# A change to a kernel

A Trainium2 kernel in raw Bass. Each change is traced through the code before it is run; then its result is given, and at the end why.

## The inputs

From the reference program:

~~~python
D_MODEL = 1024
BATCH = 1
SEQ = 1024
DEPTH = 1
N_ATTN_HEADS = 8
HEAD_DIM = 64
ATTN_WIDTH = N_ATTN_HEADS * HEAD_DIM
CONV_GROUPS = 8
CONV_WIDTH = 512
CONV_K = 3
D_FF = 4 * D_MODEL
PLE_DIM = 256
Q_BLOCK = 128
EPS = 1e-6
SPLIT_SIZES = (ATTN_WIDTH, ATTN_WIDTH, ATTN_WIDTH, CONV_WIDTH, CONV_WIDTH, CONV_WIDTH, D_MODEL, D_MODEL)
SPLIT_POINTS = tuple(int(v) for v in np.cumsum(SPLIT_SIZES)[:-1])
D_IN = sum(SPLIT_SIZES)
NSA_HEADS = 8
NSA_KV = 2
NSA_REP = NSA_HEADS // NSA_KV
RWKV_HEADS = 8
NSA_WIDTH = NSA_HEADS * HEAD_DIM
RWKV_WIDTH = RWKV_HEADS * HEAD_DIM
MIX_WIDTH = NSA_WIDTH + RWKV_WIDTH
KV_WIDTH = NSA_KV * HEAD_DIM
ROPE_DIM = HEAD_DIM // 4
ROPE_THETA = 500000.0
CMP_BLOCK = 32
CMP_STRIDE = 16
CMP_HIDDEN = 256
SEL_BLOCK = 64
SEL_TOPK = 8
WINDOW = 512
DECAY_RANK = 64
ICLR_RANK = 64
RWKV_SHIFT_WIDTH = 3 * RWKV_WIDTH + DECAY_RANK + ICLR_RANK
IN_WIDTH = sum(IN_SIZES)
SCALE = HEAD_DIM ** -0.5
RMS_EPS = 1e-6
GN_EPS = 64e-5
NEG_INF = -1e30
def setup_inputs(seed=0):
    out = dict(first_inputs(seed))
    for name, value in second_inputs(seed + 1).items():
        if name != "x":
            out[name + "_2"] = value
    return out
def setup_inputs(seed=0):
    import zlib
    import numpy as np
    out = dict(_drawn_inputs(seed))
    spreads = {}
    factors = {'g_ple': 8.0,
     'cmp_pos_k_2': 8.0,
     'cmp_w1_k_2': 6.308,
     'cmp_w2_k_2': 6.256,
     'cmp_pos_v_2': 8.0,
     'decay_up_2': 8.0,
     'k_k_2': 8.0,
     'k_a_2': 4.018,
     'gn_w_2': 4.798,
     'gn_b_2': 8.0}
    for name, (base, spread) in spreads.items():
        noise = np.random.default_rng([zlib.crc32(name.encode()), seed]).standard_normal(out[name].shape)
        drawn = base * np.exp(spread * noise) if base else spread * noise
        out[name] = __import__('jax').numpy.asarray(drawn.astype(out[name].dtype))
    for name, factor in factors.items():
        out[name] = (out[name] * factor).astype(out[name].dtype)
    return out
~~~

## The kernel

This version passes the check below. Parts that the changes do not touch are left out, as marked.

~~~python
import numpy as np
from contextlib import ExitStack
import concourse.bass as bass
from concourse import mybir
F32 = mybir.dt.float32
F32R = mybir.dt.float32r
ALU = mybir.AluOpType
ACT = mybir.ActivationFunctionType
AX = mybir.AxisListType.X
class Shared:
    def __init__(self, nc=None, io=None, ps=None, sem=None, view=None, data=None, sums=0, gates=0):
        self.nc, self.io, self.ps = nc, io, ps
        self.sem, self.view, self.data = sem, view, data
        self.sums, self.gates = sums, gates
P = 128
S = 1024
D = 1024
KT = D // P
HALF = 512
# ... lines 20 to 25 left out
SLOT = 2048
VG = 256 + 24
RING = 3
# ... lines 29 to 85 left out
ORDER, START = weight_order()
XT_AT = 0
HT_AT = 8192
RING_AT = 16384
CA_AT = RING_AT + RING * SLOT
CP_AT = CA_AT + 1024
DA_AT = CP_AT + 3072
ARENA = 53192
DA = ARENA - DA_AT
HI_AT = DA - 2 * SLOT
# ... lines 96 to 107 left out
class Count:
    def __init__(self, sem):
        self.sem, self.n = sem, 0
    def inc(self, ins):
        ins.then_inc(self.sem, 1)
        self.n += 1
        return self.n
def build(nc, io):
    with ExitStack() as ctx:
        gn_eps = ctx.enter_context(nc.sbuf_tensor("gn_eps", [P, 1], F32))[:, :]
        eps = ctx.enter_context(nc.sbuf_tensor("eps", [P, 1], F32))[:, :]
        base = -(-nc.sbuf_base // 64) * 64
        ps = ctx.enter_context(nc.psum_tensor("ps", [P, 8 * 512], F32))
        def sem(name):
            return ctx.enter_context(nc.semaphore(name))
# ... lines 123 to 134 left out
        def view(at, *shape):
            n = int(np.prod(shape))
            start, tensor = [(start, tensor) for start, end, tensor in areas if start <= at and at + n <= end][0]
            return shaped(tensor[:, at - start:at - start + n], shape)
# ... lines 139 to 143 left out
        def data(at, *shape):
            return view(DA_AT + at, *shape)
        k = Shared(nc=nc, io=io, ps=ps, sem=sem, view=view, data=data)
        k.part, k.data_part = part, lambda at, *shape: part(DA_AT + at, *shape)
        k.bank = lambda b, n=512: ps[:, b * 512:b * 512 + n]
# ... lines 149 to 152 left out
        k.used = {}
# ... lines 154 to 162 left out
        k.piece_used = []
# ... lines 164 to 168 left out
def load_weights(k, sp, last):
    for u in range(k.loaded, min(last, len(ORDER))):
        if u >= RING:
            used, value = k.used[u - RING]
            sp.wait_ge(used, value)
# ... lines 174 to 177 left out
class Tiles:
    def __init__(self, k, name, readers, banks=4):
        self.k, self.readers, self.banks = k, readers, banks
        self.filled = k.sem(f"{name}_filled")
        self.emptied = {r: k.sem(f"{name}_emptied_{r}") for r in ("a", "v") if r in readers}
        self.rank, seen = [], {"a": 0, "v": 0}
        for r in readers:
            seen[r] += 1
            self.rank.append(seen[r])
    def bank(self, n, width=512):
        return self.k.bank(n % self.banks, width)
# ... lines 189 to 191 left out
    def may_read(self, eng, n):
        eng.wait_ge(self.filled, n + 1)
    def read(self, ins, n):
        ins.then_inc(self.emptied[self.readers[n]], 1)
def norm_scratch(k):
    return (view_cp(k, 0), view_cp(k, 512)), view_cp(k, 1024), view_cp(k, 1536), view_cp(k, 2048), view_cp(k, 2560)
# ... lines 198 to 205 stand in the diff
        for n, pieces in enumerate(of_tile):
            for piece in pieces:
                if piece not in index:
                    index[piece] = self.base + len(self.what)
                    self.what.append(piece)
                self.last[index[piece]] = n
            self.of_tile.append([index[piece] for piece in pieces])
        for i in range(len(self.what)):
# ... lines 214 to 220 stand in the diff
    def whole(self, p):
        return self.k.view(self.at(p), SLOT // 2)
    def lo(self, p):
        return self.k.part(self.at(p), SLOT // 2)
    def may_split(self, p, n, limit):
        if p >= self.base + len(self.what) or n == 0 and p - self.base >= limit:
            return False
        if p - self.places >= self.base and self.last[p - self.places] >= n:
# ... lines 229 to 236 stand in the diff
            block_landed(self.k, eng, self.what[p - self.base][0])
            cast = eng.copy if eng is self.k.nc.scalar else eng.tensor_copy
            cast(self.hi(p), self.whole(p)).then_inc(self.k.hi_ready, 1)
            self.next += 1
    def lower_ahead(self, eng, n):
        end = self.lowered
        while self.may_split(end, n, self.places):
            end += 1
        self.lower(eng, end - self.base)
    def lower(self, g, upto=None):
        end = self.base + (len(self.what) if upto is None else upto)
        first, self.lowered = self.lowered, end
        for p in range(first, end):
            g.wait_ge(self.k.hi_ready, p + 1)
            g.tensor_tensor(self.lo(p), self.whole(p), self.hi(p).bitcast(F32), ALU.subtract).then_inc(self.k.lo_ready, 1)
    def ready(self, pe, n):
        pe.wait_ge(self.k.lo_ready, max(self.of_tile[n]) + 1)
def split_tile(k, v, hi, lo, whole):
    v.wait_ge(k.vec.sem, k.vec.inc(v.tensor_copy(hi, whole)))
    return v.tensor_tensor(lo, whole, hi.bitcast(F32), ALU.subtract)
def three_passes(pe, out, pairs):
    for i, ((ah, al), (bh, bl), wait) in enumerate(pairs):
# ... lines 259 to 278 left out
def input_phase(k):
# ... lines 280 to 284 left out
    sg = (k.data(20480, HALF), view_cp(k, 2560))
# ... lines 286 to 290 left out
    turned = [k.view(XT_AT + 7172, 512)] + [view_cp(k, 1024 + 512 * i) for i in range(3)]
    kept_gates = k.view(HT_AT, 2, 8, HALF)
    branches, yc_lo, o_lo = k.data_part(8192, 8, HALF), k.data_part(4096, 4, S), k.data_part(0, 4, S)
    sq, acc, root, rstd, _ = norm_scratch(k)
# ... lines 295 to 301 left out
    at = {d: n for n, d in enumerate(dense)}
    N = len(dense)
    TAIL = 4
    tiles = Tiles(k, "in", ["v" if s in ("cc", "cb") else "a" for _, s, _ in dense], banks=3)
# ... lines 306 to 314 left out
    pieces = Pieces(k, tiles.filled, [units_of(*d) for d in dense])
    for n, d in enumerate(dense):
        for unit, _ in units_of(*d):
# ... lines 318 to 322 left out
    last = [c == 0 for _, i, c in chunks]
# ... lines 324 to 330 left out
    sem = k.sem
# ... lines 332 to 335 left out
    k.kept = [sem(f"gates_kept{i}") for i in range(2)]
    gate_tiles = [d for d in dense if d[1] in ("ga", "gc") and at[d] < N - 2]
    z_ready, keep_ready, beta_ready, w_ready = sem("z_ready"), sem("keep_ready"), sem("beta_ready"), sem("weight_ready")
    turn_mm, turn_read, av_mm, o_read = sem("weight_turned"), sem("turned_read"), sem("values_done"), sem("o_read")
    conv_done = sem("conv_done")
    k.branch_ready, k.gates_in = sem("branches_split"), [sem(f"gates_in{i}") for i in range(5)]
    def rows(e):
        return slice(64 * e, 64 * e + 64)
# ... lines 344 to 609 left out
                    v.tensor_copy(ident_r, k.const("ident")).then_inc(const_ready, 1)
# ... lines 611 to 634 left out
def stream_phase(k):
# ... lines 636 to 644 left out
    sg = k.view(HT_AT, 2, 8, HALF)
# ... lines 646 to 651 left out
    sq, acc, root, rstd, tmp = norm_scratch(k)
# ... lines 653 to 665 left out
    plan = [(st, h, i, s, m) for st, h in stages for i, (s, m) in enumerate(parts[st])]
    at = {(st, h, s, m): n for n, (st, h, _, s, m) in enumerate(plan)}
# ... lines 668 to 694 left out
    for st, h, i, s, m in plan:
# ... lines 696 to 700 left out
        if (st, h, i) in residual_at:
            half, _, ts = residual_at[st, h, i]
# ... lines 703 to 706 left out
    for st, h, i, _, _ in plan:
        fresh += sum(by_vector for _, _, _, by_vector in squares_at[st, h, i])
        for half, t in gated_at.get((st, h, i), ()):
# ... lines 710 to 712 left out
    tiles = Tiles(k, "st", [reader(s, m) for _, _, _, s, m in plan])
    def unit(st, h, s, m):
        if st == "pp":
            return START["pp"]
        base = START[st, h]
# ... lines 718 to 726 left out
    pieces = Pieces(k, tiles.filled, [split_of(st, h, s, m) for st, h, _, s, m in plan])
    for n, (st, h, _, s, m) in enumerate(plan):
        for one, _ in split_of(st, h, s, m):
# ... lines 730 to 743 left out
    with nc.Block() as block:
# ... lines 745 to 896 left out
        def _(v):
# ... lines 898 to 915 left out
            def low(k_hi, lo, whole_, hi):
                v.wait_ge(k.act.sem, k_hi)
                return v.tensor_tensor(lo, whole_, hi.bitcast(F32), ALU.subtract)
# ... lines 919 to 922 left out
            for n, (st, h, i, s, m) in enumerate(plan):
# ... lines 924 to 940 left out
                if here in residual_at:
                    half, gain, ts = residual_at[here]
# ... lines 943 to 949 left out
                if here in normed_at:
                    half, gain, ts = normed_at[here]
# ... lines 952 to 961 left out
                if s in ("ya", "yc"):
# ... lines 963 to 967 left out
                    if s == "yc":
                        v.wait_ge(tiles.emptied["v"], tiles.rank[n])
                        v.tensor_tensor(mix[:, m], sg[:, 0, m], g, ALU.add).then_inc(mix_sum, 1)
# ... lines 971 to 978 left out
                elif s == "up":
                    low(ff_hi[h, m], ff[:, KT + m % 8], ff_whole[:, KT + m % 8], ff[:, m % 8]).then_inc(ff_ready, 1)
                if st == "mlp" and h == 1 and 61 <= i < 63:
                    low(p_cast[i - 61], p_lo[:, i - 61], p[:, i - 61], p_hi[:, i - 61]).then_inc(h_ready, 1)
                for half, t in gated_at.get(here, ()):
                    g, x = f[:, t], k.xT[:, t, cols(half)]
# ... lines 985 to 990 stand in the diff
    q2, qr = k.data(8192, 4, S), k.data(18688, 4, S)
    kc_vc, kskw = k.data(0, 2, S), k.data(2048, 2, S)
    vsvw, gl = k.data(4096, 2, nt, P), k.data(6144, nt, 3, 8)
    mixn = k.data(12544, 4, S)
# ... lines 995 to 1011 left out
    k.last, stay = k.view(CA_AT + 816, 13), k.view(CA_AT + 832, 13)
# ... lines 1013 to 1018 left out
    def rows(g):
        return slice(64 * g, 64 * g + 64)
# ... lines 1021 to 1030 left out
    N = len(items)
# ... lines 1032 to 1037 left out
        kind, t, _ = items[i]
# ... lines 1039 to 1076 left out
    sem = k.sem
    k.h1_in, k.evicted, first_mm = sem("h1_in"), sem("projection_out"), sem("scores_first")
    k.kept_before = 16 * 15
# ... lines 1080 to 1086 left out
    t_mm, t_copied = sem("turned"), {"a": sem("turned_copied_a"), "v": sem("turned_copied_v")}
# ... lines 1088 to 1092 left out
    woven = IN3_TILES
    W = len(woven)
# ... lines 1095 to 1097 left out
    def unit_of(s, m):
        if s == "gnsa":
            return (START["nsa"] + 3 * (m // 2), m % 2)
        base = START["in3", 0]
        return {"wdad": (base, 0), "k3": (base + 1 + m, 0), "r3": (base + 1 + m, 1),
                "v3": (base + 5 + m // 2, m % 2), "grwkv": (base + 7 + m // 2, m % 2)}[s]
    pieces = Pieces(k, in3.filled, [[unit_of(s, m)] for s, m in woven], places=2)
    for n, (s, m) in enumerate(woven):
# ... lines 1106 to 1111 stand in the diff
    total = KT * (W - BEFORE)
    for x, (i, c) in enumerate(slots):
        while done < total and done * len(slots) < total * (x + 2) and i >= free_at:
# ... lines 1115 to 1123 left out
    with nc.Block() as block:
        @block.sync
        def _(sp):
            for n in range(W):
# ... lines 1128 to 1132 left out
                sp.dma_start(io["raw_keep"][:, n * HALF:(n + 1) * HALF], bounce).then_inc(k.kept[0], 16)
# ... lines 1134 to 1136 left out
            sp.wait_ge(k.kept[0], k.kept_before + 16 * W)
        @block.tensor
        def _(pe):
            pe.wait_ge(k.cp_in, 32)
            ident = k.const("ident")
# ... lines 1142 to 1299 left out
        def _(a):
# ... lines 1301 to 1348 left out
            for i in range(N + 2):
# ... lines 1350 to 1355 left out
                if i < N:
                    copy_turned(i, slice(1 if len(of_item[i]) > 2 else 0, None))
                if i == FIRST - 1:
                    pieces.split_ahead(a, BEFORE)
# ... lines 1360 to 1365 stand in the diff
            v.wait_ge(k.rope_in, 16)
            v.wait_ge(k.spilled, 16)
            def shift_woven(n):
                s, m = woven[n]
                if s in MU_AT:
                    i = MU_AT[s] + m
                    v.wait_ge(k.evicted, len([t for t in woven[:n + 1] if t[0] in MU_AT]))
                    v.tensor_copy(k.last[:, i:i + 1], in3_bank[:, HALF - 1:HALF])
                    ins = v.scalar_tensor_tensor(bounce[:, 1:HALF], in3_bank[:, 0:HALF - 1], k.const("shift_mu_2")[:, i:i + 1],
                                                 bounce[:, 1:HALF], ALU.mult, ALU.add)
                else:
                    in3.may_read(v, n)
                    v.wait_ge(k.kept[0], k.kept_before + 16 * n)
# ... lines 1379 to 1382 left out
            def step(ins):
                v.wait_ge(k.vec.sem, k.vec.inc(ins))
# ... lines 1385 to 1462 left out
            def importance(t):
# ... lines 1464 to 1468 left out
                four = pw.rearrange("p g (b f) -> p g b f", f=4)
# ... lines 1470 to 1525 left out
            def gather(i):
# ... lines 1527 to 1533 left out
                four = lambda x: x.rearrange("p (j c) -> p j c", j=4)
                if kind == "win":
                    v.tensor_tensor(out, four(k.bank(unit_bank[kind, t])), four(bsb[:, u % 2]), ALU.mult).then_inc(o_read, 1)
# ... lines 1537 to 1542 left out
            for i in range(N + 3):
# ... lines 1544 to 1555 left out
                    select(chosen[i])
                if i == FIRST - 1:
                    pieces.lower_ahead(v, BEFORE)
# ... lines 1559 to 1564 stand in the diff
            g_.wait_ge(k.cp_in, 32)
            g_.wait_ge(k.spilled, 16)
            for i, (x, tile, h) in enumerate(swaps):
# ... lines 1568 to 1609 left out
CHUNK = 64
NCHUNK = S // CHUNK
LEVELS = 6
GN_EPS = 64e-5
DECAY = float(np.exp(-0.5))
CD = {}
_at = 0
for _name, _n in (("mask", 128), ("level", LEVELS * CHUNK), ("eye", CHUNK), ("up", 512), ("resets", 1024)):
    CD[_name] = (_at, _n)
# ... lines 1619 to 1621 left out
def gates_phase(k):
    nc, io = k.nc, k.io
    r3, k3, v3 = k.data(0, 4, S), k.data(4096, 4, S), k.data(8192, 4, S)
    mixn, KK, A, wdad = k.data(12544, 4, S), k.data(12544, 4, S), k.data(17664, 4, S), k.data(16640, 1, S)
# ... lines 1626 to 1632 stand in the diff
    plan, tiles = IN3_TILES, k.in3
# ... lines 1634 to 1653 stand in the diff
    def wide(b):
        return k.ps[:, b * 512:b * 512 + S]
    with nc.Block() as block:
        @block.sync
        def _(sp):
            kept = io["raw_keep"].rearrange("p (n c) -> p n c", c=HALF)
            def back(to, s, landed):
                first = plan.index((s, 0))
                step = 2 if s in ("k3", "r3") else 1
                sp.dma_start(to, kept[:, first:first + step * to.shape[1]:step]).then_inc(landed, 16)
            back(raw["gnsa"], "gnsa", gnsa_in)
            back(wdad[:, :, cols(0)], "wdad", wdad_in)
            sp.dma_start(k.view(CP_AT, CD_N), io["consts_d"]).then_inc(k.cp_in, 16)
            back(k3[:, :, cols(0)], "k3", k3_in)
            back(r3[:, :, cols(0)], "r3", raw_in)
            back(v3[:, :, cols(0)], "v3", raw_in)
            back(raw["grwkv"], "grwkv", raw_in)
            load_weights(k, sp, START["in3", 1] + 5)
# ... lines 1672 to 1690 stand in the diff
                s, m = plan[n - N]
                tiles.may_fill(pe, n)
                pieces.ready(pe, n)
                p = pieces.of_tile[n][0]
                pairs = [((pieces.hi(p)[:, t * P:(t + 1) * P], pieces.lo(p)[:, t * P:(t + 1) * P]),
                          (H[:, t], H[:, KT + t]), None) for t in range(KT)]
                three_passes(pe, tiles.bank(n), pairs).then_inc(tiles.filled, 1)
# ... lines 1698 to 1724 left out
            for n in range(N, 2 * N):
# ... lines 1726 to 1735 left out
                if (s, m) == ("v3", 0):
                    kk_norm(3)
                if s == "v3" and m:
# ... lines 1739 to 1744 stand in the diff
            def sigmoid_gate(n):
                s, m = plan[n - N]
                for h in range(2):
# ... lines 1748 to 1750 left out
                    elif m == 0:
                        a.wait_ge(*((gnsa_in, 32) if s == "gnsa" else (raw_in, 48)))
                    x = tiles.bank(n) if h else raw[s][:, m]
                    if s == "gnsa":
                        if g >= 2:
                            a.wait_ge(gated, g - 1)
                        a.activation(sg_nsa[:, h], x, ACT.Sigmoid).then_inc(sg_ready, 1)
                    else:
                        if m:
                            a.wait_ge(tiles.emptied["v"], at["grwkv", m - 1] + 1)
                        elif h == 0:
                            a.wait_ge(a_used, 4)
                        a.activation(sg if h == 0 else raw["gnsa"][:, m], x, ACT.Sigmoid).then_inc(sg_ready, 1)
            def keep_gate(m):
                a.wait_ge(tiles.emptied["v"], at["grwkv", m] + 1)
                for h in range(2):
                    a.dma_start(io["gate_keep"][:, m * S + h * HALF:m * S + (h + 1) * HALF],
                                raw[("grwkv", "gnsa")[h]][:, m]).then_inc(k.kept[h], 16)
            def evict(n):
# ... lines 1770 to 1772 left out
                a.activation(dest[s][:, m, cols(1)], tiles.bank(n), ACT.Identity, scale=stay[:, i:i + 1]).then_inc(k.evicted, 1)
            def square(m):
                a.wait_ge(tiles.emptied["v"], at["k3", m] + 1)
                if m == 0:
                    a.wait_ge(k3_in, 32)
                a.activation(A[:, m], k3[:, m], ACT.Square, scale=kk_[:, m:m + 1]).then_inc(kq_ready, 1)
            def norm_root(m):
                a.wait_ge(kn_mm, m + 1)
                a.activation(A[:, m], wide(4), ACT.Sqrt).then_inc(kn_root, 1)
            def iclr(m):
                a.wait_ge(a_mm, m + 1)
                a.wait_ge(kn_read, m + 1)
                a.activation(A[:, m], wide(6), ACT.Sigmoid, bias=a0[:, m:m + 1]).then_inc(a_ready, 1)
            def decay(m):
                a.wait_ge(w_mm, m + 1)
                a.activation(L[:, m], wide(4 + 2 * (m % 2)), ACT.Sigmoid, bias=w0[:, m:m + 1]).then_inc(w_read, 1)
            for n in range(N, 2 * N):
# ... lines 1790 to 1801 left out
                if s == "wdad":
                    a.wait_ge(tiles.emptied["v"], n + 1)
                    a.wait_ge(wdad_in, 32)
                    a.activation(wdad[0:64], wdad[0:64], ACT.Tanh).then_inc(tanh_done, 1)
# ... lines 1806 to 1812 left out
                if s == "k3" and m:
                    square(m)
                    norm_root(m - 1)
                if (s, m) == ("v3", 0):
# ... lines 1817 to 1822 stand in the diff
            mu, kk_, ka = k.const("shift_mu_2"), k.const("k_k_2"), k.const("k_a_2")
            def step(ins):
                v.wait_ge(k.vec.sem, k.vec.inc(ins))
            def gate(n):
                s, m = plan[n - N]
                for h in range(2):
                    g = 2 * m + h
                    x = sg_nsa[:, h] if s == "gnsa" else sg if h == 0 else raw["gnsa"][:, m]
                    v.wait_ge(sg_ready, g + 1 + (8 if s == "grwkv" else 0))
# ... lines 1832 to 1847 left out
            def normalise(m):
# ... lines 1849 to 1854 left out
                v.scalar_tensor_tensor(KK[:, m], k3[:, m], kk_[:, m:m + 1], root, ALU.mult, ALU.mult).then_inc(kn_read, 1)
            def rate(m):
                v.wait_ge(a_ready, m + 1)
                for h in range(2):
                    step(v.tensor_scalar(tmp[h], A[:, m, cols(h)], ka[:, m:m + 1], no_iclr[:, m:m + 1], ALU.mult, ALU.add))
                    step(v.tensor_tensor(k3[:, m, cols(h)], k3[:, m, cols(h)], tmp[h], ALU.mult))
                v.nop().then_inc(a_used, 1)
            def run(m):
                v.wait_ge(w_read, m + 1)
# ... lines 1864 to 1890 stand in the diff
    L, A, KK = k.view(XT_AT, 4, S), k.data(17664, 4, S), k.data(12544, 4, S)
    low = lambda at, *shape: k.view(HT_AT + at, *shape)
    high = lambda at, *shape: k.view(XT_AT + 4096 + at, *shape)
    gate = (L[:, :, 0:HALF], low(0, 4, HALF))
    mask, level = k.view(CP_AT + CD["mask"][0], P), k.view(CP_AT + CD["level"][0], LEVELS, CHUNK)
    eye = k.view(CP_AT + CD["eye"][0], CHUNK)
    def five(tile):
# ... lines 1898 to 1918 stand in the diff
        "inv_x_mm", "inv_x", "inv_w_mm", "inv_t", "inv_g"))
    x_bank, w_bank, G = (2, 4), (3, 7), (slice(0, 2), slice(2, 4))
    zs_mm, z_ready, u_mm, u_ready, y_mm, y_read, s_mm, s_ready = (
# ... lines 1922 to 1932 left out
    plan = [(h, m) for h in range(2) for m in range(8)]
    tiles = Tiles(k, "out", ["v"] * 16)
    units = [START["wout", h] + m // 2 for h, m in plan]
    pieces = Pieces(k, tiles.filled, [[(unit, m % 2)] for unit, (_, m) in zip(units, plan)])
    for n, unit in enumerate(units):
        k.used[unit] = (tiles.filled, n + 1)
# ... lines 1939 to 1954 left out
    def at(c):
        return slice(c * CHUNK, (c + 1) * CHUNK)
    def four(b, width=CHUNK):
        return k.bank(b, 4 * width).rearrange("p (m c) -> p m c", m=4)
    def half(b, at):
        return k.bank(b)[:, at:at + 2 * CHUNK].rearrange("p (m c) -> p m c", m=2)
    def bc(x, n=4):
        return x.unsqueeze(1).to_broadcast((x.shape[0], n, x.shape[1]))
    with nc.Block() as block:
        @block.sync
# ... lines 1965 to 1970 stand in the diff
                sp.wait_ge(bo_in, 4 * (h + 1))
                sp.dma_start(k3[:, :, cols(h)], part("mix_keep", h)).then_inc(mix_in[h], 16)
            sp.wait_ge(y_mm, C)
            sp.wait_ge(s_ready, C)
            kept = io["x_keep"].rearrange("p (t s) -> p t s", t=KT)
            for (ts, h), (landed, _) in zip(((slice(0, 4), 0), (slice(4, 8), 0), (slice(0, 8), 1)), x_back):
                sp.dma_start(k.xT[:, ts, cols(h)], kept[:, ts, cols(h)]).then_inc(landed, 16)
# ... lines 1978 to 1987 left out
        def _(pe):
            ident = k.const("ident")
# ... lines 1990 to 2005 left out
            def bonus(i):
# ... lines 2007 to 2011 left out
                block_sum(2, i, r3[:, i % 4, cols(i // 4)]).then_inc(bo_mm, 1)
            def project(n):
# ... lines 2014 to 2022 left out
                three_passes(pe, tiles.bank(n), pairs).then_inc(tiles.filled, 1)
# ... lines 2024 to 2033 left out
            def group_pairs(i, bank, at, lhs, rhs):
                out = k.bank(bank)[:, at:at + 2 * CHUNK].rearrange("p (m c) -> p m c", m=2)
                for m in range(2):
                    for e in range(2):
# ... lines 2038 to 2058 stand in the diff
                    last = pe.transpose(four(1, P)[:, m], vt, ident)
                last.then_inc(turn_mm, 1)
            def value_part(c):
                pe.wait_ge(turn_read, 2 * c + 2)
# ... lines 2063 to 2088 left out
            def solve(c):
# ... lines 2090 to 2096 left out
                pairs(6, lambda m, e: gg[rows(e), c % 2, m], lambda m, e: zz[rows(e), 0, m]).then_inc(u_mm, 1)
# ... lines 2098 to 2108 left out
            def state_product(c):
                pe.wait_ge(z_ready, c + 1)
                if 8 <= c < 12:
                    pe.wait_ge(d_ready, c - 7)
                for m in range(4):
                    for e in range(2):
# ... lines 2115 to 2121 stand in the diff
                if c < C:
                    inv_x(c, 0)
                    turn(c)
# ... lines 2125 to 2157 left out
                    bonus(3 + n)
                if n == 9:
                    total(0)
# ... lines 2161 to 2168 stand in the diff
                    a.wait_ge(done, i - 1)
                a.activation(sq(i), cc(i), ACT.Square).then_inc(q2_ready, 1)
            def inverse_root(i):
                a.wait_ge(var_mm, i + 1)
                a.activation(sq(i), sums_at(1, i // 4), ACT.Ln, bias=k.gn_eps, scale=1.0 / HD).then_inc(ln_done, 1)
                a.wait_ge(ln_done, i + 1)
                a.activation(sq(i), sq(i), ACT.Exp, scale=-0.5).then_inc(root2, 1)
            def split_hi(i):
                t = i % 4
                if i < 4:
                    a.wait_ge(done, 5 + i)
                    a.copy(hi_r[:, t, cols(1)], r3[:, t, cols(1)]).then_inc(mix_hi, 1)
                else:
                    a.wait_ge(mix_in[1], 32)
                    a.copy(hi_n[:, t, cols(1)], k3[:, t, cols(1)]).then_inc(mix_hi, 1)
# ... lines 2184 to 2191 left out
            def out_root(h):
# ... lines 2193 to 2195 left out
                a.activation(root, k.bank(7), ACT.Sqrt, bias=k.eps, scale=1.0 / D).then_inc(root_done, 1)
            def exps(c):
                if c >= 2:
# ... lines 2199 to 2214 stand in the diff
                if c < C:
                    a.wait_ge(turn_mm, 2 * c + 1)
                    if c >= 2:
                        a.wait_ge(y_mm, c - 1)
                    a.copy(bkt[:, c % 2], four(0, P)).then_inc(turn_read, 1)
                    a.wait_ge(turn_mm, 2 * c + 2)
                    a.copy(uv[64:128, c % 2], four(1, P)[64:128]).then_inc(turn_read, 1)
                if c >= 1:
                    a.wait_ge(u_mm, c)
                    for e in range(2):
                        a.copy(uv[0:64, (c - 1) % 2, :, rows(e)], four(6)[rows(e)]).then_inc(u_ready, 1)
                if c < C:
                    for l in range(1, LEVELS):
                        n = (LEVELS - 1) * c + l
                        for i in range(2):
# ... lines 2230 to 2232 left out
                            a.copy(xx[:, l % 2, G[i]], half(x_bank[i], 0)).then_inc(x_ready[i], 1)
                        if l == 3 and c >= 1:
                            a.wait_ge(y_mm, c)
                            a.copy(A[:, :, at(c - 1)], four(6)).then_inc(y_read, 1)
# ... lines 2237 to 2264 left out
        def _(v):
# ... lines 2266 to 2317 left out
            def combine(c):
                v.wait_ge(zs_mm, c + 1)
                v.wait_ge(zv_ready, c + 1)
                if c >= 1:
                    v.wait_ge(u_mm, c)
                v.tensor_tensor(zz[:, 0], four(5), zv[:, c % 2], ALU.add).then_inc(z_ready, 1)
# ... lines 2324 to 2328 left out
                                ALU.mult).then_inc(s_ready, 1)
            def masked(c):
                v.wait_ge(raw_mm, c + 1)
# ... lines 2332 to 2338 stand in the diff
                    combine(c - 1)
                if c < C:
                    v.wait_ge(off_ready, LEVELS * c + 1)
# ... lines 2342 to 2344 left out
                    for i in range(2):
                        v.wait_ge(x_mm[i], LEVELS * c + 1)
                        v.tensor_tensor(tt[:, 0, G[i]], half(x_bank[i], 0), bc(eye, 2), ALU.add).then_inc(t_ready[i], 1)
                    v.wait_ge(zv_mm, c + 1)
                    v.tensor_copy(zv[:, c % 2], four(0)).then_inc(zv_ready, 1)
# ... lines 2350 to 2394 left out
                    scale_out(0)
            take(15)
            scale_out(1)
# ... lines 2398 to 2419 stand in the diff
                n = k.pool.inc(g.tensor_tensor(r3[:, m, here], r3[:, m, here], k3[:, m, here], ALU.mult))
                g.wait_ge(k.pool.sem, n)
                g.tensor_scalar(r3[:, m, here], r3[:, m, here], rk[:, m:m + 1], None, ALU.mult).then_inc(bo_in, 1)
            def add_square(n):
# ... lines 2424 to 2427 left out
                if m == 0:
                    g.tensor_copy(oacc[h], osq[n % 2]).then_inc(acc_ready, 1)
# ... lines 2430 to 2436 stand in the diff
                g.wait_ge(mab_ready, c + 1)
                for l in range(LEVELS):
                    if c >= 2:
                        g.wait_ge(x_mm[1], LEVELS * (c - 1))
                    g.tensor_tensor(off[:, c % 2, l], mab[:, c % 2], bc(level[:, l]), ALU.mult).then_inc(off_ready, 1)
# ... lines 2442 to 2450 left out
def pack(inputs):
# ... lines 2452 to 2457 left out
    def tiles(w, c0, n=256):
# ... lines 2459 to 2487 left out
        blocks["gnsa", j] = tiles(w2["gnsa"], j * 256)
        blocks["grwkv", j] = tiles(w2["grwkv"], j * 256)
        blocks["v3", j] = tiles(w2["v"], j * 256)
# ... lines 2491 to 2501 left out
    blocks["wdad", 0] = tiles(w2["wdad"], 0, 128)
# ... lines 2503 to 2515 left out
        at, n = CA[name]
# ... lines 2517 to 2532 left out
        at, n = CC[name]
# ... lines 2534 to 2549 left out
    for base in (0, 64):
# ... lines 2551 to 2562 left out
    at = CD["level"][0]
# ... lines 2564 to 2567 left out
    cd[:, CD["eye"][0]:CD["eye"][0] + 64] = np.tile(np.eye(64), (2, 1))
# ... lines 2569 to 2573 left out
def kernel(**inputs):
# ... lines 2575 to 2578 left out
    io = {name[3:]: nc.dram_tensor(name, a.shape, F32, kind="ExternalInput").ap() for name, a in arrays.items()}
    for name, n in KEPT.items():
        io[name] = nc.dram_tensor(name, (P, n), F32, kind="Internal").ap()
    io["out"] = nc.dram_tensor("out_T", (D, S), F32, kind="ExternalOutput").ap()
# ... lines 2583 to 2585 left out
~~~

## The check

Each version is built for the chip and then run in the instruction-level simulator with its race detector on. The run must end, and the outputs must be finite and agree with the reference within bounds. A version can fail by a data race, a semaphore race, a deadlock, NaN or inf, wrong values, a read of memory that it has not written, or a refusal by the build. The simulator fills memory that was never written with NaN and refuses most reads of bytes that still belong to an earlier tile. The race detector takes semaphore waits and drains, with what follows from them, as order. Queue order serves between TensorE's matmuls and transposes, except in the row-tile case below; on another engine it does not order a compute instruction's write after an earlier compute instruction's read, whatever the distance. It also counts as data races, when nothing orders them, two engines on one PSUM bank and 32-partition quadrant, reads included; two matmuls from different row tiles of one tiling mode into one bank and quadrant; and two Pool instructions in which different Q7 cores both read or both write the same 16 partitions, the cores being counted from each operand's start partition. A wait on an engine's compute instruction covers its earlier compute instructions. Most reads of SBUF or PSUM bytes last written under another tensor's name are refused, padding included.

## Change 1, to the kernel above

~~~diff
--- before.py
+++ after.py
@@ -198,8 +198,8 @@
 def view_cp(k, at, n=512):
     return k.view(CP_AT + at, n)
 class Pieces:
-    def __init__(self, k, filled, of_tile, places=4):
-        self.k, self.base, self.filled, self.places = k, len(k.piece_used), filled, places
+    def __init__(self, k, filled, of_tile, places=4, turned=0):
+        self.k, self.base, self.filled, self.places, self.turned = k, len(k.piece_used), filled, places, turned
         self.what, self.last = [], {}
         index = {}
         self.of_tile = []
@@ -214,7 +214,7 @@
             k.piece_used.append((filled, self.last[self.base + i] + 1))
         self.next = self.lowered = self.base
     def hi(self, p):
-        return self.k.data_part(HI_AT + (4 - self.places + p % self.places) * (SLOT // 2), SLOT // 2)
+        return self.k.data_part(HI_AT + (4 - self.places + (p + self.turned) % self.places) * (SLOT // 2), SLOT // 2)
     def at(self, p):
         unit, half = self.what[p - self.base]
         return RING_AT + (unit % RING) * SLOT + half * (SLOT // 2)
@@ -229,8 +229,8 @@
             return False
         unit = self.what[p - self.base][0]
         return not (unit >= RING and self.k.used[unit - RING][0] is self.filled and self.k.used[unit - RING][1] > n)
-    def split_ahead(self, eng, n, limit=4):
-        while self.may_split(self.next, n, limit):
+    def split_ahead(self, eng, n, limit=4, most=1000):
+        while self.next - self.base < most and self.may_split(self.next, n, limit):
             p = self.next
             if p >= 4:
                 eng.wait_ge(*self.k.piece_used[p - self.places])
@@ -985,6 +985,10 @@
                     v.wait_ge(tiles.emptied["a"], tiles.rank[at["gate", half, "gate", t]])
                     step(v.tensor_tensor(g, g, pp_out[half][:, t], ALU.mult))
                     v.tensor_tensor(x, x, g, ALU.add).then_inc(x_new, 1)
+def later_piece(s, m):
+    base = START["in3", 1]
+    return {"gnsa": (base + m // 2, m % 2), "wdad": (base + 2, 0), "k3": (base + 3 + m, 0), "r3": (base + 3 + m, 1),
+            "v3": (base + 7 + m // 2, m % 2), "grwkv": (base + 9 + m // 2, m % 2)}[s]
 def nsa_phase(k):
     nc, io = k.nc, k.io
     nt = S // P
@@ -1106,6 +1110,10 @@
         k.used[unit_of(s, m)[0]] = (in3.filled, n + 1)
     for i, j in enumerate((1, 2, 4, 5)):
         k.used[START["nsa"] + j] = (hid_mm, i + 1)
+    k.later_pieces = Pieces(k, in3.filled, [[] for _ in range(W)] + [[later_piece(s, m)] for s, m in woven], turned=1)
+    for n, (s, m) in enumerate(woven):
+        k.used[later_piece(s, m)[0]] = (in3.filled, W + n + 1)
+    assert k.later_pieces.base % 4 == 1
     BEFORE, FIRST = 4, 3
     slots = [(i, 2 if len(of_item[i]) > 2 else 0) for i in range(FIRST, place["sel", 5, 3])]
     steps, ends_tile, done, free_at = {}, {}, 0, -1
@@ -1360,6 +1368,9 @@
                 for n in ends_tile.get(i, ()):
                     scale_woven(n)
                     pieces.split_ahead(a, n + 1)
+                    if n == W - 1:
+                        a.wait_ge(in3.filled, W)
+                        k.later_pieces.split_ahead(a, W, most=2)
         @block.vector
         def _(v):
             v.wait_ge(k.cp_in, 32)
@@ -1559,6 +1570,8 @@
                 for n in ends_tile.get(i, ()):
                     shift_woven(n)
                     pieces.lower_ahead(v, n + 1)
+                    if n == W - 1:
+                        k.later_pieces.lower(v, 2)
         @block.gpsimd
         def _(g_):
             g_.wait_ge(k.rope_in, 16)
@@ -1626,7 +1639,7 @@
     L = k.view(XT_AT, 4, S)
     raw = {"gnsa": k.view(XT_AT + 4096, 4, HALF), "grwkv": k.view(XT_AT + 6144, 4, HALF)}
     sg_nsa = k.data(18688, 2, HALF)
-    sg, tmp = view_cp(k, 2560), (view_cp(k, 2560), k.data(21760, HALF))
+    sg, tmp = k.data(16640, HALF), (view_cp(k, 2560), k.data(21760, HALF))
     up, resets = k.view(CP_AT + CD["up"][0], 512), k.view(CP_AT + CD["resets"][0], S)
     stay, no_iclr = k.view(CA_AT + 832, 13), k.view(CP_AT + 2128, 4)
     H = k.part(HT_AT, 16, HALF)
@@ -1634,20 +1647,16 @@
     N = len(plan)
     at = {p: N + n for n, p in enumerate(plan)}
     dest = {"r3": r3, "k3": k3, "v3": v3, "wdad": wdad}
-    def piece_of(s, m):
-        base = START["in3", 1]
-        return {"gnsa": (base + m // 2, m % 2), "wdad": (base + 2, 0), "k3": (base + 3 + m, 0), "r3": (base + 3 + m, 1),
-                "v3": (base + 7 + m // 2, m % 2), "grwkv": (base + 9 + m // 2, m % 2)}[s]
-    pieces = Pieces(k, tiles.filled, [[] for _ in range(N)] + [[piece_of(s, m)] for s, m in plan])
-    for s, m in plan:
-        k.used[piece_of(s, m)[0]] = (tiles.filled, at[s, m] + 1)
+    pieces = k.later_pieces
     sem = k.sem
     sg_ready, gated = sem("sigmoid_gate_ready"), sem("gate_used")
     tanh_done, w_mm, w_read = sem("tanh_done"), sem("decay_mm"), sem("decay_read")
     kq_ready, kn_mm, kn_root, kn_read = sem("kk_squares"), sem("kk_norm_mm"), sem("kk_norm_root"), sem("kk_norm_read")
     a_mm, a_ready, a_used, k.prep_done = sem("iclr_mm"), sem("iclr_ready"), sem("iclr_used"), sem("prep_done")
     raw_in, gnsa_in, wdad_in, k3_in = sem("raw_in"), k.gates_in[4], k.p_in, k.rope_in
-    kept_before = [k.kept_before + 16 * N, 16 * 15]
+    k.kept_gates = [k.kept_before + 16 * N + 16 * 4, 16 * 15 + 16 * 4]
+    k.exp_ready, k.ops_ready, k.raw_mm = sem("chunk_exp"), sem("chunk_operands"), sem("chunk_raw")
+    chunk = chunk_buffers(k)
     shifted = [p for p in plan if p[0] in MU_AT]
     def cols(h):
         return slice(h * HALF, (h + 1) * HALF)
@@ -1672,19 +1681,14 @@
             sp.wait_ge(gated, 8)
             sp.dma_start(io["mix_keep"], k.data(12544, 4096)).then_inc(k.spilled, 16)
             load_weights(k, sp, START["wout", 0] + RING)
-            for i in range(2):
-                sp.wait_ge(k.kept[i], kept_before[i] + 16 * 4)
             sp.wait_ge(raw_in, 48)
         @block.gpsimd
         def _(g):
             n = k.pool.inc(g.memset(resets, 1.0))
             g.wait_ge(k.pool.sem, n)
             k.resets_ready = k.pool.inc(g.memset(resets.rearrange("p (c t) -> p c t", t=CHUNK)[:, :, 0:1], 0.0))
-            for m in range(4):
-                pieces.lower(g, 17 + m)
-                g.wait_ge(a_used, m + 1)
-                g.tensor_tensor(A[:, m], A[:, m], KK[:, m], ALU.mult).then_inc(k.prep_done, 1)
-            pieces.lower(g)
+            g.wait_ge(k.prep_done, 12)
+            chunk_operands(k, g, chunk, 0)
         @block.tensor
         def _(pe):
             def project(n):
@@ -1739,6 +1743,7 @@
                     iclr(m - 1)
                 if (s, m) == ("grwkv", 0):
                     iclr(3)
+            chunk_raw(k, pe, chunk, 0)
         @block.scalar
         def _(a):
             w0, a0, kk_ = k.const("decay_w0_2"), k.const("iclr_a0_2"), k.const("k_k_2")
@@ -1817,6 +1822,10 @@
                     norm_root(3)
                 if s == "v3" and m:
                     iclr(m - 1)
+                if (s, m) == ("grwkv", 1):
+                    a.wait_ge(k.prep_done, 8)
+                    chunk_exps(k, a, chunk, 0)
+            a.preload_act_table_set("natural_log_exp_and_others")
             keep_gate(3)
         @block.vector
         def _(v):
@@ -1864,27 +1873,74 @@
                 for h in range(2):
                     v.tensor_tensor_scan(L[:, m, cols(h)], resets[:, cols(h)], L[:, m, cols(h)], 0.0, ALU.mult, ALU.add
                                          ).then_inc(k.prep_done, 1)
+            def add_rate(m):
+                v.wait_ge(a_used, m + 1)
+                v.tensor_tensor(A[:, m], A[:, m], KK[:, m], ALU.mult).then_inc(k.prep_done, 1)
             step(v.tensor_scalar(no_iclr, ka, -1.0, 1.0, ALU.mult, ALU.add))
             for n in range(N, 2 * N):
                 s, m = plan[n - N]
-                if (s, m) == ("grwkv", 0):
-                    rate(2)
-                    rate(3)
+                pieces.lower_ahead(v, n)
                 if s in ("gnsa", "grwkv"):
                     gate(n)
                 else:
                     shift(n)
+                if (s, m) == ("k3", 1):
+                    v.wait_ge(k.pool.sem, k.resets_ready)
+                if s == "k3" and m:
+                    run(m - 1)
                 if s == "r3" and m:
                     normalise(m - 1)
+                if (s, m) == ("v3", 0):
+                    run(3)
                 if (s, m) == ("v3", 1):
                     normalise(3)
                 if s == "v3" and m >= 2:
                     rate(m - 2)
-                if (s, m) == ("grwkv", 0):
-                    v.wait_ge(k.pool.sem, k.resets_ready)
-                if s == "grwkv" and m:
-                    run(m - 1)
-            run(3)
+                    add_rate(m - 2)
+                if s == "grwkv" and m < 2:
+                    rate(2 + m)
+                    add_rate(2 + m)
+def chunk_buffers(k):
+    low = lambda at, *shape: k.view(HT_AT + at, *shape)
+    def four_of(tile):
+        return tile.rearrange("p a (c d) -> p a c d", c=4)
+    def early(at, n):
+        return k.view(CP_AT + CD["resets"][0] + at, 4 * n).rearrange("p (c d) -> p c d", c=4)
+    b = Shared()
+    b.L, b.A, b.KK = k.view(XT_AT, 4, S), k.data(17664, 4, S), k.data(12544, 4, S)
+    b.r3, b.k3 = k.data(0, 4, S), k.data(4096, 4, S)
+    b.ra = [x.rearrange("p (c d) -> p c d", c=4) for x in (view_cp(k, 2560), low(0, 4 * P), low(512, 4 * P))]
+    bk, er, ek = four_of(low(1024, 2, 4 * P)), four_of(low(2048, 2, 4 * CHUNK)), four_of(low(2560, 2, 4 * CHUNK))
+    b.bk = lambda c: bk[:, c % 2] if c else early(512, P)
+    b.er = lambda c: er[:, c % 2] if c else early(0, CHUNK)
+    b.ek = lambda c: ek[:, c % 2] if c else early(256, CHUNK)
+    b.last_er, b.er_neg = k.view(CP_AT + 2140, 4, 4), k.data(17408, 4, CHUNK)
+    return b
+def chunk_exps(k, a, b, c):
+    at = slice(c * CHUNK, (c + 1) * CHUNK)
+    a.activation(b.last_er[:, c % 4], b.L[:, :, (c + 1) * CHUNK - 1], ACT.Exp, scale=-DECAY)
+    a.activation(b.er(c), b.L[:, :, at], ACT.Exp, scale=-DECAY)
+    a.activation(b.ek(c), b.L[:, :, at], ACT.Exp, scale=DECAY).then_inc(k.exp_ready, 1)
+def chunk_operands(k, g, b, c):
+    at, o = slice(c * CHUNK, (c + 1) * CHUNK), b.ra[c % 3]
+    g.wait_ge(k.exp_ready, c + 1)
+    g.tensor_tensor(o[:, :, 0:64], b.r3[:, :, at], b.er(c), ALU.mult)
+    g.tensor_scalar(o[:, :, 64:65], b.KK[:, :, c * CHUNK:c * CHUNK + 1], -1.0, None, ALU.mult)
+    n = k.pool.inc(g.tensor_scalar(b.er_neg, b.er(c), -1.0, None, ALU.mult))
+    g.wait_ge(k.pool.sem, n)
+    k.pool.inc(g.tensor_tensor(o[:, :, 65:128], b.KK[:, :, c * CHUNK + 1:(c + 1) * CHUNK], b.er_neg[:, :, 0:63], ALU.mult))
+    o = b.bk(c)
+    g.tensor_tensor(o[:, :, 0:64], b.A[:, :, at], b.ek(c), ALU.mult)
+    g.tensor_tensor(o[:, :, 64:128], b.k3[:, :, at], b.ek(c), ALU.mult).then_inc(k.ops_ready, 1)
+    g.wait_ge(k.pool.sem, k.pool.n)
+def chunk_raw(k, pe, b, c):
+    pe.wait_ge(k.ops_ready, c + 1)
+    for m in range(4):
+        for e in range(2):
+            half = slice(64 * e, 64 * e + 64)
+            last = pe.matmul(k.bank(e if c else 4 + e).rearrange("p (m c) -> p m c", m=4)[:, m], b.bk(c)[half, m],
+                             b.ra[c % 3][half, m], start=True, stop=True)
+    last.then_inc(k.raw_mm, 1)
 def rwkv_phase(k):
     nc, io = k.nc, k.io
     r3, k3, v3 = k.data(0, 4, S), k.data(4096, 4, S), k.data(8192, 4, S)
@@ -1898,21 +1954,19 @@
         return tile.rearrange("p (a b) (c d) -> p a b c d", a=2, c=4)
     def four_of(tile):
         return tile.rearrange("p a (c d) -> p a c d", c=4)
-    ra = [x.rearrange("p (c d) -> p c d", c=4) for x in (low(0, 4 * P), low(512, 4 * P), view_cp(k, 2560))]
-    bk, last_er = four_of(low(1024, 2, 4 * P)), k.view(CP_AT + 2140, 4, 4)
-    er, ek = four_of(low(2048, 2, 4 * CHUNK)), four_of(low(2560, 2, 4 * CHUNK))
+    chunk = chunk_buffers(k)
+    ra, last_er = chunk.ra, chunk.last_er
     mm, mab = five(low(3072, 4, 4 * P)), four_of(low(5120, 2, 4 * CHUNK))
     bkt, uv, zv = four_of(low(5632, 2, 4 * P)), four_of(low(6656, 2, 4 * P)), four_of(low(7680, 2, 4 * CHUNK))
     off, tt = five(high(0, 2 * LEVELS, 4 * CHUNK)), four_of(high(3072, 1, 4 * CHUNK))
     gg, zz = four_of(high(3328, 2, 4 * CHUNK)), four_of(high(3840, 1, 4 * CHUNK))
     xx, st = four_of(k.data(16640, 2, 4 * CHUNK)), four_of(k.data(17152, 1, 4 * CHUNK))
-    er_neg = k.data(17408, 4, CHUNK)
     sem = k.sem
     mt = [(m, h) for m in range(4) for h in range(2)]
     def rows(e):
         return slice(64 * e, 64 * e + 64)
-    exp_ready, ops_ready, raw_mm, mm_ready, mab_ready = (sem("chunk_exp"), sem("chunk_operands"), sem("chunk_raw"),
-                                                         sem("chunk_masked"), sem("chunk_mab"))
+    exp_ready, ops_ready, raw_mm = k.exp_ready, k.ops_ready, k.raw_mm
+    mm_ready, mab_ready = sem("chunk_masked"), sem("chunk_mab")
     off_ready, turn_mm, turn_read, zv_mm, zv_ready = (sem("chunk_levels"), sem("chunk_turned"), sem("chunk_turned_read"),
                                                       sem("chunk_zv_mm"), sem("chunk_zv"))
     x_mm, x_ready, w_mm, t_ready, g_ready = ([sem(f"{name}{i}") for i in range(2)] for name in (
@@ -1965,6 +2019,8 @@
         def _(sp):
             def part(name, h):
                 return io[name].rearrange("p (m s) -> p m s", m=4)[:, :, cols(h)]
+            for i in range(2):
+                sp.wait_ge(k.kept[i], k.kept_gates[i])
             sp.wait_ge(exp_ready, 8)
             sp.dma_start(gate[0], part("gate_keep", 0)).then_inc(gate_in[0], 16)
             for h in range(2):
@@ -2038,21 +2094,15 @@
                         last = pe.matmul(out[rows(e), m], lhs(2 * i + m, e), rhs(2 * i + m, e), start=True, stop=True)
                 return last
             def raw(c):
-                pe.wait_ge(ops_ready, c + 1)
-                if c >= 1:
-                    pe.wait_ge(zv_ready, c)
-                    pe.wait_ge(turn_read, 2 * c)
-                for m in range(4):
-                    for e in range(2):
-                        last = pe.matmul(four(e, P)[:, m], bk[rows(e), c % 2, m], ra[c % 3][rows(e), m], start=True,
-                                         stop=True)
-                last.then_inc(raw_mm, 1)
+                pe.wait_ge(zv_ready, c)
+                pe.wait_ge(turn_read, 2 * c)
+                chunk_raw(k, pe, chunk, c)
             def turn(c):
                 pe.wait_ge(mm_ready, 2 * c + 2)
                 if 10 <= c < 14:
                     pe.wait_ge(ln_done, c - 9)
                 for m in range(4):
-                    last = pe.transpose(four(0, P)[:, m], bk[:, c % 2, m], ident)
+                    last = pe.transpose(four(0, P)[:, m], chunk.bk(c)[:, m], ident)
                 last.then_inc(turn_mm, 1)
                 for m in range(4):
                     vt = k.data(8192 + m * S + c * CHUNK - CHUNK, P)
@@ -2115,7 +2165,6 @@
                         last = pe.matmul(four(5)[rows(e), m], bkt[:, c % 2, m, rows(e)], uv[:, c % 2, m, rows(e)],
                                          start=True, stop=True)
                 last.then_inc(s_mm, 1)
-            raw(0)
             for c in range(C + 1):
                 if c >= 1:
                     state_part(c - 1)
@@ -2161,8 +2210,6 @@
             total(1)
         @block.scalar
         def _(a):
-            a.wait_ge(k.prep_done, 12)
-            a.preload_act_table_set("natural_log_exp_and_others")
             def square(i):
                 a.wait_ge(d_ready, i + 1)
                 if i >= 2:
@@ -2199,16 +2246,13 @@
                     a.wait_ge(ops_ready, c - 1)
                 if c >= 4:
                     a.wait_ge(s_ready, c - 3)
-                a.activation(last_er[:, c % 4], L[:, :, (c + 1) * CHUNK - 1], ACT.Exp, scale=-DECAY)
-                a.activation(er[:, c % 2], L[:, :, at(c)], ACT.Exp, scale=-DECAY)
-                a.activation(ek[:, c % 2], L[:, :, at(c)], ACT.Exp, scale=DECAY).then_inc(exp_ready, 1)
+                chunk_exps(k, a, chunk, c)
             def both_heads(c):
                 a.wait_ge(mm_ready, 2 * c + 2)
                 if c >= 2:
                     a.wait_ge(off_ready, LEVELS * (c - 1))
                 a.copy(mab[0:64, c % 2], mm[0:64, c % 2, 0, :, 64:128])
                 a.copy(mab[64:128, c % 2], mm[0:64, c % 2, 1, :, 64:128]).then_inc(mab_ready, 1)
-            exps(0)
             exps(1)
             both_heads(0)
             for c in range(C + 1):
@@ -2332,7 +2376,7 @@
                 if c >= 2:
                     v.wait_ge(y_mm, c - 1)
                 for e in range(2):
-                    v.tensor_tensor(mm[:, c % 2, e], four(e, P), bc(mask), ALU.mult).then_inc(mm_ready, 1)
+                    v.tensor_tensor(mm[:, c % 2, e], four(e if c else 4 + e, P), bc(mask), ALU.mult).then_inc(mm_ready, 1)
             masked(0)
             for c in range(C + 1):
                 if c >= 1:
@@ -2398,22 +2442,11 @@
         @block.gpsimd
         def _(g):
             def operands(c):
-                g.wait_ge(exp_ready, c + 1)
                 if c >= 3:
                     g.wait_ge(y_mm, c - 2)
                 if c >= 2:
                     g.wait_ge(turn_read, 2 * c - 3)
-                o = ra[c % 3]
-                g.tensor_tensor(o[:, :, 0:64], r3[:, :, at(c)], er[:, c % 2], ALU.mult)
-                g.tensor_scalar(o[:, :, 64:65], KK[:, :, c * CHUNK:c * CHUNK + 1], -1.0, None, ALU.mult)
-                n = k.pool.inc(g.tensor_scalar(er_neg, er[:, c % 2], -1.0, None, ALU.mult))
-                g.wait_ge(k.pool.sem, n)
-                k.pool.inc(g.tensor_tensor(o[:, :, 65:128], KK[:, :, c * CHUNK + 1:(c + 1) * CHUNK],
-                                           er_neg[:, :, 0:63], ALU.mult))
-                o = bk[:, c % 2]
-                g.tensor_tensor(o[:, :, 0:64], A[:, :, at(c)], ek[:, c % 2], ALU.mult)
-                g.tensor_tensor(o[:, :, 64:128], k3[:, :, at(c)], ek[:, c % 2], ALU.mult).then_inc(ops_ready, 1)
-                g.wait_ge(k.pool.sem, k.pool.n)
+                chunk_operands(k, g, chunk, c)
             rk = k.const("r_k_2")
             def bonus_in(i):
                 m, here = i % 4, cols(i // 4)
@@ -2430,7 +2463,8 @@
                 else:
                     g.wait_ge(acc_ready, sums_before(n))
                     g.tensor_tensor(oacc[h], oacc[h], osq[n % 2], ALU.add).then_inc(acc_ready, 1)
-            operands(0)
+            for i in range(2):
+                g.wait_ge(k.kept[i], k.kept_gates[i])
             for c in range(C):
                 if 8 <= c < 12:
                     bonus_in(c - 8)
~~~

### Trace

**Step 1, the hunks in order.**
- `Pieces`: new `turned` shifts the slot in `hi`; `split_ahead` gains `most`.
- `later_piece`: the old `piece_of`, moved to module level.
- `nsa_phase`: builds `k.later_pieces` (`places=4, turned=1`), sets `k.used`, asserts base % 4 == 1; ScalarE splits two pieces at `n == W - 1` and VectorE lowers two.
- `gates_phase` setup: `sg` moves from CP 2560 to data 16640; new `k.kept_gates`, `k.exp_ready`, `k.ops_ready`, `k.raw_mm`, `chunk`.
- Gates sync: waits on `k.kept` dropped.
- Gates Pool: lowering and the `A*KK` product removed; chunk 0 operands added.
- Gates TensorE: `chunk_raw` for chunk 0, banks 4 and 5.
- Gates ScalarE: `chunk_exps` at ("grwkv", 1), then a table preload.
- Gates VectorE: `lower_ahead` per tile; `run`, `rate` and the new `add_rate` re-placed.
- Helpers `chunk_buffers`, `chunk_exps`, `chunk_operands`, `chunk_raw`.
- `rwkv_phase`: uses the helpers, rotates `ra`, adds `k.kept` waits on sync and Pool, removes chunk 0 work, and `masked(0)` reads banks 4 and 5.

**Step 2, slots of the first two later pieces.** Does their `hi` overwrite a live slot? With `places=2` the woven pieces use slots 2 and 3 (`4 - 2 + p % 2`). With base % 4 = 1 and `turned=1`, piece base takes slot (1+1)%4 = 2 and base+1 takes 3. The latest readers of those slots are the woven matmuls, and `a.wait_ge(in3.filled, W)` precedes the split. Then `may_split(p, W, 4)`: n is not 0, `p - 4 < base`, and any in3 `used` value of W is not greater than W, so both may split. `most=2` stops there. The lowering waits `hi_ready >= p + 1`. The slots are free. Whether the first in3 half-1 unit is loaded inside the nsa block lies in left-out lines.

**Step 3, lowering in gates on VectorE.** At n = N, `lower_ahead` admits pieces base+2 and base+3; base+4 is refused because `last[base] = N >= N`. At N+1, base+4 is admitted, and so on to the sixteenth or whichever is last. Each waits on ScalarE's `hi_ready`. The ScalarE calls of `split_ahead` are left out, so their placement cannot be checked here.

**Step 4, the early buffers over `resets`.** CP offsets: mask 0, level 128, eye 512, up 576, resets 1088 to 2112. `early` puts er at 1088, ek at 1344, bk at 1600 to 2112. Does `chunk_exps` overwrite `resets` before the scans read it? The scans increment `prep_done` twice per m. VectorE runs `run(0)`, `run(1)`, `run(2)` at k3 tiles 1, 2, 3 and `run(3)` at ("v3", 0): count 8. The first `add_rate` is at ("v3", 2), count 9. So `a.wait_ge(k.prep_done, 8)` means all eight scans, and the overlay is ordered. The first scan is itself behind `v.wait_ge(k.pool.sem, k.resets_ready)`.

**Step 5, `sg` at data 16640.** It covers 16640 to 17152, the first half of `wdad` (16640 to 17664). Who still reads `wdad`? The decay and iclr products. ScalarE's first write of `sg` is behind `a.wait_ge(a_used, 4)`; `rate(3)` waits `a_ready >= 4`, and `iclr(3)` waits `a_mm >= 4`, so that wait closes the iclr readers. It therefore still does work, now for `wdad`, and it must be reachable. Where does VectorE raise `a_used` to 4?

**Step 6, `a_used` by hand.** The only increment is `v.nop().then_inc(a_used, 1)` at the end of `rate(m)`. The new VectorE loop calls it here:
- ("v3", 2): `rate(0)`, count 1.
- ("v3", 3): `rate(1)`, count 2.
- ("grwkv", 0): `gate(n)` first, then `rate(2)` under `if s == "grwkv" and m < 2`.
- ("grwkv", 1): `gate(n)` first, then `rate(3)`, count 4.

The removed lines had `rate(2)` and `rate(3)` at ("grwkv", 0) ahead of `gate(n)`, making the count 4 before that gate.

Now `gate` at ("grwkv", 0), h = 0: g = 0, so `v.wait_ge(sg_ready, g + 1 + 8)` waits for 9. The gnsa branch increments `sg_ready` four tiles × two halves = 8 times. The ninth must be the grwkv branch of `sigmoid_gate`, m = 0, h = 0. That branch reads `elif h == 0: a.wait_ge(a_used, 4)` before its activation. No hunk falls on this code: the offset goes from +4 after the TensorE hunk to +5 at the next ScalarE hunk, accounted for by the added `chunk_raw` line, so the wait stands.

ScalarE thus waits for count 4 while VectorE stands at count 2, waiting for the activation behind that wait. Each engine runs its own instruction stream in order, so neither can go around.

**Step 7, can another order of tiles or another increment free it?** Could a later grwkv sigmoid provide the ninth `sg_ready`? For m ≥ 1 ScalarE waits on `tiles.emptied["v"]` for the previous grwkv tile, which VectorE empties in its gate. Could `rate(3)` come before ("grwkv", 0)? It sits after `gate` of ("grwkv", 1), which needs `sg_ready >= 11`; that also includes the blocked activation. No other call of `rate` remains in the printed VectorE loop, which is shown whole. The cycle is independent of timing.

**Step 8, remaining places.** `ra[0]` at CP 2560 shares bytes with `tmp[0]`; Pool's `g.wait_ge(k.prep_done, 12)` follows `add_rate(3)`, and so the `rate` readers. The 12 is 8 scans plus 4 products. Beyond that, Pool, TensorE's `chunk_raw` and `chunk_exps` would all wait behind the blocked engines, since ("grwkv", 1) is never reached. In `rwkv_phase`, `masked(0)` reading banks 4 and 5 matches `chunk_raw`'s `4 + e`. The `Shared()` object has defaults for every argument, so it builds.

**Step 9, forecast.** Splitting, overlay and bank moves hold on the printed lines. The moved `rate` calls make `a_used >= 4` depend on two gates, the first of which depends on `a_used >= 4`. This occurs on every schedule. Possible faults in left-out lines are weaker than this cycle. The run should stop in the gates block with ScalarE on `a_used` and VectorE on `sg_ready`.

Verdict before the run: it deadlocks (chance of passing: 3 in 100).

### Result

The version deadlocked.

~~~text
DeadlockException: Deadlock detected!
simulate(): machine quiescent with 41 timeline(s) still parked — deadlock:
  core 0 I-18834: parked on SemWait { wait: SyncWait { sync_type: semaphore, id: 206, ant_name: Some("prep_done"), wait_mode: sem_ge_imm, wait_value: Some(12), wait_reg: None }, receive_overhead_ns: 8 }
  core 0 I-19432: parked on SemWait { wait: SyncWait { sync_type: semaphore, id: 209, ant_name: Some("chunk_operands"), wait_mode: sem_ge_imm, wait_value: Some(1), wait_reg: None }, receive_overhead_ns: 29 }
  core 0 I-19586: parked on SemWait { wait: SyncWait { sync_type: semaphore, id: 205, ant_name: Some("iclr_used"), wait_mode: sem_ge_imm, wait_value: Some(4), wait_reg: None }, receive_overhead_ns: 8 }
[cut]
~~~

## Trying a fix

Step 6 found this. The message's third line, `iclr_used` at 4, is its `a_used` wait; `prep_done` 12 and `chunk_operands` 1 are followers; the rest is cut. Both `rate(2)` and `rate(3)` must precede `gate(n)` at ("grwkv", 0), the order the passing version has.

~~~diff
--- before.py
+++ after.py
@@ -1881,4 +1881,7 @@
                 s, m = plan[n - N]
                 pieces.lower_ahead(v, n)
+                if (s, m) == ("grwkv", 0):
+                    rate(2)
+                    rate(3)
                 if s in ("gnsa", "grwkv"):
                     gate(n)
@@ -1899,5 +1902,4 @@
                     add_rate(m - 2)
                 if s == "grwkv" and m < 2:
-                    rate(2 + m)
                     add_rate(2 + m)
 def chunk_buffers(k):
~~~

`a_used` reaches 4 before VectorE waits for the ninth `sg_ready`, so the cycle is open. `rate(3)` needs `iclr(3)`, which likely still precedes the sigmoid on ScalarE, as the passing order required. `add_rate(2)` and `add_rate(3)` still bring `prep_done` to 12 after a gate that follows `raw_in` 48. The risk is a second fault that never ran before: the early chunk buffers or the moved `k.kept` waits against left-out lines. Chance of passing: 82 in 100.

The patched version passed the check.

The run confirms that the old order of `rate(2)` and `rate(3)` opens the cycle; it was not run on a chip. The patch cures the fault and gives up the change's placing of these two calls after the gates. "must precede" holds only while ScalarE's `a.wait_ge(a_used, 4)` stands: dropping it, now that `sg` no longer shares bytes with `tmp[0]`, is another place to mend. That `iclr(3)` precedes the sigmoid was a guess at left-out lines, marked likely. The passing run settles it: `rate(3)` needs the fourth `a_ready`, so with `iclr(3)` behind that wait ScalarE would have waited forever.

## Why change 1 failed

The deciding rule is this: each engine runs its stream in order, and neither stream can pass a wait whose increment stands behind the other's wait. Before the change, the two `rate` calls ahead of the gate protected these lines. A chip would hang too (not run); the Trainium skill's page on debugging hangs lists unsatisfiable semaphore waits as a cause.

The trace in hindsight. The forecast was right. Step 6 decided it, and step 7 closed the ways out.

Step 3 left its end open in "to the sixteenth or whichever is last": the plan has 5 × 4 + 1 = 21 tiles and as many pieces, so the last is the twenty-first.

Step 6 misplaces an offset: it is +4 before the line that adds `chunk_raw`, and +5 after it. The conclusion that no hunk falls on `sigmoid_gate` still holds.

Step 5's "It therefore still does work, now for `wdad`" is false. `iclr(3)` comes before the sigmoid on ScalarE, so its `a_mm` wait already orders the iclr readers, and the `a_used` wait adds nothing for them. The patched version keeps the `a_used` wait.

Steps 2 and 3 left the first unit's load and the gates `split_ahead` calls open, in left-out lines; the patched version settles them for the check.

To carry over. When work that raises a semaphore is moved later on one engine, list every wait on that semaphore and check that none guards an increment the moved work now stands behind. When a buffer moves as well, check whether the wait that guarded its old place is still needed.
